# A change to a kernel

A Trainium2 kernel in Tile. Each change is traced through the code before it is run; then its result is given, and at the end why.

## The inputs

From the reference program:

~~~python
D_MODEL = 2048
BATCH = 1
SEQ = 256
DEPTH = 2
GRID_W = 64
CTX_LEN = 256
EPS = 1e-6
NA_HEADS = 16
NA_HEAD_DIM = 128
NA_WIDTH = NA_HEADS * NA_HEAD_DIM
NA_KH = 8
NA_KW = 16
SSD_HEAD_DIM = 64
SSD_WIDTH = D_MODEL
SSD_HEADS = SSD_WIDTH // SSD_HEAD_DIM
SSD_GROUPS = 8
SSD_HPG = SSD_HEADS // SSD_GROUPS
SSD_STATE = 128
SSD_CONV = 5
SSD_CHUNK = 128
SSD_XBC = SSD_WIDTH + 2 * SSD_GROUPS * SSD_STATE
SC_WIDTH = D_MODEL
SC_CONV = 3
MIX_WIDTH = NA_WIDTH + SSD_WIDTH
COL_Q = 0
COL_GATE_A = COL_Q + NA_WIDTH
COL_Z = COL_GATE_A + NA_WIDTH
COL_K = COL_Z + SSD_WIDTH
COL_V = COL_K + NA_WIDTH
COL_XBC = COL_V + NA_WIDTH
COL_DT = COL_XBC + SSD_XBC
EVEN_IN = COL_DT + 2 * SSD_HEADS
ODD_IN = 4 * SC_WIDTH
N_EVEN = (DEPTH + 1) // 2
N_ODD = DEPTH // 2
DEPTH_2 = 1
CHUNK = 64
Q_BLOCK = 128
HEAD_DIM = 128
D_MIX = D_MODEL
D_SB = D_MIX // 2
D_CH = D_MIX - D_SB
N_HEADS_SB = D_SB // HEAD_DIM
N_HEADS_CH = D_CH // HEAD_DIM
LEFT_CHUNKS = 8
BAND = LEFT_CHUNKS + 1
REL_CLIP = 256
def setup_inputs(seed=0):
    out = dict(first_inputs(seed))
    for name, value in second_inputs(seed + 1).items():
        if name != "x":
            out[name + "_2"] = value
    return out
def setup_inputs(seed=0):
    import zlib
    import numpy as np
    out = dict(_drawn_inputs(seed))
    spreads = {}
    factors = {'ctx': 2.874,
     'ssd_conv_b': 7.522,
     'ssd_d': 7.229,
     'ssd_norm_g': 4.451,
     'q_norm_g': 8.0,
     'k_norm_g': 8.0,
     'na_rpb': 8.0,
     'norm_g_2': 6.776,
     'q_norm_g_2': 8.0,
     'k_norm_g_2': 8.0,
     'rel_bias_2': 8.0}
    for name, (base, spread) in spreads.items():
        noise = np.random.default_rng([zlib.crc32(name.encode()), seed]).standard_normal(out[name].shape)
        drawn = base * np.exp(spread * noise) if base else spread * noise
        out[name] = jnp.asarray(drawn.astype(out[name].dtype))
    for name, factor in factors.items():
        out[name] = (out[name] * factor).astype(out[name].dtype)
    return out
~~~

## The kernel

This version passes the check below. Parts that the changes do not touch are left out, as marked.

~~~python
from collections import deque
from contextlib import ExitStack
from itertools import cycle
import concourse.bass as bass
import concourse.tile as tile
from concourse import mybir
from concourse._compat import with_exitstack
F32 = mybir.dt.float32
F32R = mybir.dt.float32r
ACTF = mybir.ActivationFunctionType
ALU = mybir.AluOpType
AXL = mybir.AxisListType
D = 2048
S = 256
KT = D // 128
EPS = 1e-6
NEG = -1e30
Q0, GA0, Z0, K0, V0, XBC0, DT0 = 0, 2048, 4096, 6144, 8192, 10240, 14336
@with_exitstack
def two_blocks(
    ctx: ExitStack,
    tc: tile.TileContext,
# ... lines 23 to 51 left out
):
    nc = tc.nc
    w_in = w_in[0]
    cst = ctx.enter_context(tc.tile_pool(name="cst", bufs=1))
    wk = ctx.enter_context(tc.tile_pool(name="wk", bufs=1))
    dram = ctx.enter_context(tc.tile_pool(name="dram", bufs=1, space=bass.MemoryType.DRAM))
    psp = ctx.enter_context(tc.tile_pool(name="psp", bufs=1, space=bass.MemoryType.PSUM))
    ACC, AUX = 5, 3
    def acc():
        return psp.tile([128, 512], F32, tag="acc", bufs=ACC, name="acc")
    def aux():
        return psp.tile([128, 512], F32, tag="aux", bufs=AUX, name="aux")
    TAGS = {"w8": (8, 2), "y8": (8, 4), "q4": (4, 1), "g4": (4, 1), "pa": (2, 2),
            "a2": (2, 2), "b2": (2, 2), "c2": (2, 2), "d2": (2, 2), "p2": (2, 2), "ac": (2, 1),
            "t1": (1, 2), "u1": (1, 2), "x1": (2, 2), "jk": (0.5, 1)}
    def work(shape, tag, dtype=F32):
        return wk.tile(shape, dtype, tag=tag, bufs=TAGS[tag][1], name=tag)
    def tap(name, ap):
        if taps is not None and name in taps:
            nc.sync.dma_start(out=taps[name], in_=ap)
    def act(out, in_, func=ACTF.Identity, **kw):
        nc.scalar.activation(out=out, in_=in_, func=func, **kw)
    def tt(out, a, b, op, eng=None):
        (eng or nc.vector).tensor_tensor(out=out, in0=a, in1=b, op=op)
    def ts(out, a, s1, op0, s2=None, op1=None):
        if op1 is None:
            nc.vector.tensor_scalar(out=out, in0=a, scalar1=s1, scalar2=None, op0=op0)
        else:
            nc.vector.tensor_scalar(out=out, in0=a, scalar1=s1, scalar2=s2, op0=op0, op1=op1)
    def stt(out, a, s, b, op0, op1):
        nc.vector.scalar_tensor_tensor(out=out, in0=a, scalar=s, in1=b, op0=op0, op1=op1)
    def flat(t):
        return t.rearrange("p a b -> p (a b)")
    def mm(o, lhsT, rhs, start=True, stop=True):
        nc.tensor.matmul(out=o, lhsT=lhsT, rhs=rhs, start=start, stop=stop, skip_group_check=True)
    def tr(o, src, idn=None):
        nc.tensor.transpose(out=o, in_=src, identity=ident if idn is None else idn)
    ADD, SUB, MUL, MAX = ALU.add, ALU.subtract, ALU.mult, ALU.max
    ident = cst.tile([128, 128], F32, name="ident")
    ones_r = cst.tile([128, 128], F32R, name="ones_r")
    ones = ones_r.bitcast(F32)
    mhalf = cst.tile([128, 16], F32, name="mhalf")
# ... lines 94 to 98 left out
    zer_one = cst.tile([128, 3], F32, name="zer_one")
    nc.gpsimd.memset(zer_one, 0.0)
    nc.gpsimd.memset(zer_one[:, 1:2], 1.0)
    def sel(name, keep, step, cm, op, fill, base=0):
        t = cst.tile([128, 128], F32, name=name)
        nc.gpsimd.memset(t, keep)
        nc.gpsimd.affine_select(out=t, in_=t, pattern=[[step, 128]], compare_op=op, fill=fill, base=base, channel_multiplier=cm)
        return t
    nc.gpsimd.affine_select(out=ident, in_=ident, pattern=[[-1, 128]], compare_op=ALU.not_equal, fill=1.0, base=0, channel_multiplier=1)
# ... lines 108 to 111 left out
    NR = 0
    for names, ap in ((("c",), r16(c[0])), (("cc",), r16(c_con)),
# ... lines 114 to 118 left out
        for i, nm in enumerate(names):
            col_of[nm] = NR + i * (n // len(names))
        rows.append((NR, ap, n))
        NR += n
    ends = [32] + list(range(160, NR, 128)) + [NR]
    vecs = cst.tile([128, NR], F32, name="vecs")
    x8 = [work([128, D], "y8") for _ in range(4)]
    def vcol(name, k=0, n=1):
        b = col_of[name] + k
        return vecs[:, b:b + n]
    cond = cst.tile([128, KT, 2], F32, name="cond")
    row_t = {}
    def load_rows(i):
        beg, end = ends[i - 1] if i else 0, ends[i]
        rt = work([end - beg, 128], ("t1", "c2", "u1", "u1", "jk")[i])
        for r0, ap, n in rows:
            a, b = max(r0, beg), min(r0 + n, end)
            if a < b:
                load = (nc.scalar if i == 1 else nc.sync).dma_start(out=rt[a - beg:b - beg, :], in_=ap[a - r0:b - r0, :])
                if i > 1:
                    tc.keep_in_program_order(load)
        row_t[i] = rt
    def turn_rows(i):
        beg, end = ends[i - 1] if i else 0, ends[i]
        rt = row_t[i]
        ps = aux()
        tr(ps[:, 0:end - beg], rt, ident[0:end - beg, 0:end - beg])
        nc.vector.tensor_copy(out=vecs[:, beg:end], in_=ps[:, 0:end - beg])
    load_rows(0)
    turn_rows(0)
    th = work([128, 32], "t1")
    act(th, vcol("c", 0, 32), ACTF.Tanh, scale=0.5)
    stt(th, th, 1.0, vcol("c", 0, 32), ADD, MUL)
    ts(cond, th.rearrange("p (j k) -> p k j", j=2), 0.5, MUL)
    def rstd_of(dst, ss, n, inv):
        v = wk.tile([128, 16], F32, tag="rs", bufs=4, name="rsv")
        ts(v[:, 0:n], ss, inv, MUL, EPS, ADD)
        tt(dst, v[:, 0:n], mhalf[:, 0:n], ALU.pow, nc.gpsimd)
    def load_raw(W, kt0, n, col0, ncol):
        raw = wk.tile([128, n, ncol], F32, tag="raw", bufs=4, name="raw")
        nc.sync.dma_start(out=raw, in_=W[kt0 * 128:(kt0 + n) * 128, col0:col0 + ncol].rearrange("(k p) c -> p k c", p=128))
        return raw
    def split(raw, shape, tag, bufs):
        h = wk.tile(shape, F32R, tag=tag + "h", bufs=bufs, name=tag + "h")
        l = wk.tile(shape, F32R, tag=tag + "l", bufs=bufs, name=tag + "l")
        nc.scalar.copy(out=h, in_=raw)
        tt(l, raw, h.bitcast(F32), SUB)
        return h, l
    gqk = cst.tile([128, 1], F32, name="gqk")
    gqk2 = cst.tile([128, 1], F32, name="gqk2")
    load_rows(1)
    turn_rows(1)
    def later_rows():
        for i in range(2, len(ends)):
            turn_rows(i)
        stt(gqk, vcol("q_g"), 128.0 ** -0.5, vcol("k_g"), MUL, MUL)
        stt(gqk2, vcol("q_g2"), 128.0 ** -0.5, vcol("k_g2"), MUL, MUL)
        for nm, n in (("conv_w", 160), ("conv_b", 32)):
            ts(vcol(nm, 0, n), vcol(nm, 0, n), 0.5, MUL)
    def token_norms():
        for j in range(4):
            src = (x if j < 2 else con)[0]
            nc.sync.dma_start(out=x8[j], in_=src[(j % 2) * 128:(j % 2) * 128 + 128, :])
        ss0 = cst.tile([128, 4], F32, name="ss0")
        rs0 = cst.tile([128, 4], F32, name="rs0")
        junk = work([128, D], "w8")
        for j in range(4):
            act(junk, x8[j], ACTF.Square, accum_out=ss0[:, j:j + 1])
            rstd_of(rs0[:, j:j + 1], ss0[:, j:j + 1], 1, 1.0 / D)
            ts(x8[j], x8[j], rs0[:, j:j + 1], MUL)
    class Tile_:
        def __init__(self, W, kt0, n, col0, ncol, use, split_=True, before=None, after=None, steps=1):
            self.src, self.use_, self.split_ = (W, kt0, n, col0, ncol), use, split_
            self.before, self.after, self.steps = before, after, steps
        raw = None
        def load(self):
            if self.raw is None:
                self.raw = load_raw(*self.src)
        def prep(self):
            self.w = split(self.raw, list(self.raw.shape), "w", 3) if self.split_ else self.raw
        def use(self):
            self.use_(self.w)
            self.raw = self.w = None
    class Pair(Tile_):
        def __init__(self, tag, kt0, n, col0, use):
            super().__init__(ada_w[0], kt0, n, col0, 512 // n, use, split_=False)
            self.tag = tag
        def load(self):
            W, kt0, n, col0, ncol = self.src
            if TAGS.get(self.tag, (4, 1))[0] == 2:
                self.raw = [work([128, 512], self.tag) for _ in range(2)]
            else:
                t = wk.tile([128, 2, 512], F32, tag="raw", bufs=4, name="raw") if self.tag == "raw" else work([128, 2, 512], self.tag)
                self.raw = [t[:, 0], t[:, 1]]
            for i in range(2):
                if n == 4:
                    src = W[kt0 * 128:(kt0 + 4) * 128, i * D + col0:i * D + col0 + ncol].rearrange("(k p) c -> p k c", p=128)
                else:
                    src = W[(kt0 + i) * 128:(kt0 + i + 1) * 128, 0:2 * D].rearrange("p (w c) -> p w c", w=2)[:, :, col0:col0 + ncol]
                nc.sync.dma_start(out=self.raw[i].rearrange("p (a c) -> p a c", c=ncol), in_=src)
    class Stacked(Tile_):
        def prep(self):
            self.w = w = wk.tile(list(self.raw.shape), F32R, tag="wh", bufs=3, name="wh")
            nc.scalar.copy(out=w[:, :, 0:64], in_=self.raw[:, :, 64:128])
            tt(w[:, :, 64:128], self.raw[:, :, 64:128], w[:, :, 0:64].bitcast(F32), SUB)
    LOADS, SPLITS, ROWS_AT = 10, 2, 74
    ADA_RING = ("a2", "raw", "b2", "pa", "raw", "p2")
    PARTS = {"k": list(range(0, 17, 2)), "v": list(range(0, 17, 2)), "q": [0, 4, 16], "g": [0, 16]}
    SLABS = [(1, "", ()), (1, "", ())] + [(2, "kv", (2, 6))] * 7
    AFTER, READY = "qqkv", 2
    LAST1, LAST2 = (256, 256), (256, 256)
    X_AT = 2
    urgent, normal = deque(), deque()
    def step(q, n=1):
        while q and n:
            try:
                next(q[0])
                n -= 1
            except StopIteration:
                q.popleft()
    def drain(q):
        while q:
            step(q)
    def run(items):
        for i in range(-LOADS, len(items)):
            if i == X_AT - LOADS:
                token_norms()
                for it in ahead:
                    it.load()
            if i == ROWS_AT:
                for r in range(2, len(ends)):
                    load_rows(r)
            if i == ROWS_AT + 8:
                later_rows()
            if i + LOADS < len(items):
                items[i + LOADS].load()
            if 0 <= i + SPLITS < len(items):
                items[i + SPLITS].prep()
            if i < 0:
                continue
            it = items[i]
            if it.before:
                it.before()
            it.use()
            if it.after:
                it.after()
            step(urgent, 1)
            step(normal, it.steps)
    def product(kind, W, kts, col0, ncol, ps, A, k_first, k_last, before=None, after=None, steps=1, n=None):
        n = n or 1024 // ncol
        kts = list(kts)
        items = []
        def use_of(grp):
            def use(w):
                wh, wl = w
                for j, p in enumerate(ps()):
                    for q, k in enumerate(grp):
                        ah, al = A(k)
                        st, sp = k == k_first, k == k_last
                        if kind == "N":
                            o, t0 = p
                            sl = slice(t0, t0 + 128)
                            mm(o, ah[:, sl], wh[:, q], st, False)
                            mm(o, ah[:, sl], wl[:, q], False, False)
                            mm(o, al[:, sl], wh[:, q], False, sp)
                        else:
                            o, b0, t0, t1 = p
                            sl = slice(j * 128, j * 128 + 128)
                            mm(o, wh[:, q, sl], ah[:, t0:t1], st and b0, False)
                            mm(o, wh[:, q, sl], al[:, t0:t1], False, False)
                            mm(o, wl[:, q, sl], ah[:, t0:t1], False, sp)
            return use
        for i in range(0, len(kts), n):
            grp = kts[i:i + n]
            items.append(Tile_(W, grp[0], len(grp), col0, ncol, use_of(grp), steps=steps))
        items[0].before, items[-1].after = before, after
        return items
    def once(make):
        got = []
        def get():
            if not got:
                got.append(make())
            return got[0]
        return get
    def nps(toks, ncol=512):
        return once(lambda: [(acc()[:, 0:ncol], 128 * k) for k in toks])
    def tps(nb):
        def make():
            tl = [acc() for _ in range(nb // 2)]
            return [(tl[b // 2][:, (b % 2) * 256:(b % 2) * 256 + 256], b % 2 == 0, 0, 256) for b in range(nb)]
        return once(make)
    def bps(nb):
        return once(lambda: [(acc(), True, 0, 512) for _ in range(nb)])
    def banks(ps):
        return [bass.AP(p[0].tensor, p[0].offset, [list(p[0].ap[0]), [1, 512]]) for p in ps()[::2]]
    ada = {}
    for nm in ("sh0", "sc0"):
        ada[nm] = cst.tile([128, KT, 2], F32, name=nm)
    for nm in ("sh1", "sc1"):
        ada[nm] = cst.tile([128, KT], F32, name=nm)
    gates, held = {}, []
    A0 = cst.tile([128, KT, 2], F32, name="A0")
    cond4 = work([128, 4, 32], "ac")
    nc.gpsimd.memset(cond4, 0.0)
    nc.gpsimd.tensor_copy(out=cond4[:, :, 0:2], in_=cond[:, 0:4])
    sel4 = cst.tile([128, 2], F32, name="sel4")
    nc.gpsimd.memset(sel4, 0.0)
    for q in range(4):
        nc.gpsimd.affine_select(out=sel4, in_=sel4, pattern=[[-1, 2]], compare_op=ALU.not_equal, fill=1.0, base=-32 * q, channel_multiplier=1)
    hT = [None] * KT
    def A_h(k):
        return hT[k]
    def modulated(ps, scale_col, shift_col):
        n = len(scale_col)
        h = work([128, n * 256], "c2")
        for j in range(n):
            sl = slice(j * 256, j * 256 + 256)
            if shift_col is None:
                act(h[:, sl], ps[:, sl], scale=scale_col[j])
            else:
                act(h[:, sl], ps[:, sl], scale=scale_col[j], bias=shift_col[j])
        return split(h, [128, n * 256], "a", 16)
    ADA_TAGS = cycle(ADA_RING)
    def ada0_slab(s, nk):
        box = {}
        n = nk * 128
        def use_of(i):
            def use(raw):
                if i == 0:
                    box["ps"] = aux()
                    box["raw"] = []
                box["raw"] += raw
                if i % nk < nk - 1:
                    return
                k0 = i // nk * 4
                for q in range(4):
                    k = k0 + q
                    lhsT, m = (cond4[:, q], 32) if k0 == 0 else (cond[:, k], 2)
                    if nk == 1:
                        for w in range(2):
                            mm(box["ps"][q * 32:q * 32 + m, w * n:w * n + n], lhsT, box["raw"][w][:, q * n:q * n + n], k0 == 0 and w == 0, k0 == 12)
                    else:
                        mm(box["ps"][q * 32:q * 32 + m], lhsT, box["raw"][q], k0 == 0, k0 == 12)
                box["raw"] = []
                if k0 == 12:
                    urgent.append(finish())
            return use
        def finish():
            row = work([128, 2 * n], "d2")
            act(row, box["ps"][:, 0:2 * n], ACTF.Copy)
            yield
            ps = aux()
            for b in range(2 * nk):
                mm(ps[:, b * 2:b * 2 + 2], row[:, b * 128:b * 128 + 128], sel4)
            ks = slice(s, s + nk)
            two = lambda ap: ap.unsqueeze(2).to_broadcast([128, nk, 2])
            for w, nm in enumerate(("sh0", "sc0")):
                tt(ada[nm][:, ks], ps[:, w * nk * 2:(w + 1) * nk * 2].rearrange("p (k j) -> p k j", j=2), two(vcol("b_" + nm, s, nk)), ADD)
            stt(A0[:, ks], ada["sc0"][:, ks], 1.0, two(vcol("ng0", s, nk)), ADD, MUL)
            for k in range(s, s + nk):
                ps = aux()
                for j in range(4):
                    tr(ps[:, j * 128:j * 128 + 128], x8[j][:, k * 128:k * 128 + 128])
                hT[k] = modulated(ps, [A0[:, k, j:j + 1] for j in range(2)], [ada["sh0"][:, k, j:j + 1] for j in range(2)])
                yield
        return [Pair(next(ADA_TAGS), i * 4 // nk, 4 // nk, s * 128, use_of(i)) for i in range(4 * nk)]
    def ada_later(layer, part, nm):
        gate = part == 2
        def use_of(blk, q, box):
            def use(raw):
                if q == 0:
                    box["a"] = a = work([128, 512], "ac")
                    if gate:
                        nc.gpsimd.memset(a, 0.0)
                        nc.sync.dma_start(out=a[0:1], in_=ada_b[layer:layer + 1, 2 * D + blk * 512:2 * D + blk * 512 + 512])
                a = box["a"]
                for k2 in range(2):
                    k = q * 2 + k2
                    if k == 0 and not gate:
                        ts(a, raw[:, k2], cond[:, k, 0:1], MUL)
                    else:
                        stt(a, raw[:, k2], cond[:, k, 0:1], a, MUL, ADD)
                if q == 7:
                    (held if nm == "g0" and blk == 0 else urgent).append(close(blk, a))
            return use
        def close(blk, a):
            yield
            ps = aux()
            if gate:
                if nm not in gates:
                    gates[nm] = work([128, 4, 512], "w8")
                h, l = [work([128, 512], "a2", F32R) for _ in range(2)]
                nc.scalar.copy(out=h, in_=a)
                tt(l, a, h.bitcast(F32), SUB)
                yield
                mm(ps, ones_r, h, True, False)
                mm(ps, ones_r, l, False, True)
                act(gates[nm][:, blk], ps, ACTF.Copy)
            else:
                for b in range(4):
                    mm(ps[:, b:b + 1], a[:, b * 128:b * 128 + 128], ones[:, 0:1])
                tt(ada[nm][:, blk * 4:blk * 4 + 4], ps[:, 0:4], vcol("b_" + nm, blk * 4, 4), ADD)
            yield
        blocks = []
        for blk in range(4):
            box = {}
            blocks.append([Tile_(ada_w[layer], q * 2, 2, part * D + blk * 512, 512, use_of(blk, q, box), split_=False, steps=0) for q in range(8)])
        return blocks
    def mixed(items, more, every):
        out_ = []
        for i, it in enumerate(items):
            out_.append(it)
            if more and i % every == every - 1:
                out_.append(more.pop(0))
        return out_
    nwin = cst.tile([128, 64], F32, name="nwin")
    nc.gpsimd.memset(nwin, 0.0)
    for hf in range(2):
        m = nwin[64 * hf:64 * hf + 64]
        nc.gpsimd.affine_select(out=m[:, 0:48], in_=m[:, 0:48], pattern=[[1, 48]], compare_op=ALU.is_ge, fill=NEG, base=8 - 63, channel_multiplier=1)
        nc.gpsimd.affine_select(out=m[:, 16:64], in_=m[:, 16:64], pattern=[[-1, 48]], compare_op=ALU.is_ge, fill=NEG, base=7 - 16 + 63, channel_multiplier=-1)
    up_eq = sel("up_eq", 1.0, 1, -1, ALU.is_ge, 0.0)
    dn_eq = sel("dn_eq", 1.0, -1, 1, ALU.is_ge, 0.0)
    up_st = sel("up_st", 1.0, 1, -1, ALU.is_gt, 0.0)
    dn_st = sel("dn_st", 1.0, -1, 1, ALU.is_gt, 0.0)
    neg_dn = sel("neg_dn", 0.0, 1, -1, ALU.is_ge, NEG)
    neg_up = sel("neg_up", 0.0, -1, 1, ALU.is_ge, NEG)
    ntri = sel("ntri", -1.0, -1, 1, ALU.is_ge, 0.0)
    nones = cst.tile([128, 128], F32, name="nones")
    nc.gpsimd.memset(nones, -1.0)
    yT = []
    def y_tile(kt):
        while kt // 8 >= len(yT):
            yT.append(work([128, 8, 256], "y8"))
        return yT[kt // 8][:, kt % 8, :]
    def y_pairs(hs):
        def get(p):
            if p not in hs:
                t = yT[p // 4][:, (p % 4) * 2:(p % 4) * 2 + 2, :]
                hs[p] = split(flat(t), [128, 512], "a", 16)
            return hs[p]
        def A(k):
            return tuple(t[:, (k % 2) * 256:(k % 2) * 256 + 256] for t in get(k // 2))
        A.get = get
        return A
    def reversed_blocks(ap, n):
        return bass.AP(ap.tensor, ap.offset + n - 1, [list(ap.ap[0]), [n, 256 // n], [-1, n]])
    def softmax_rows(sc, nm):
        rsum = wk.tile([128, 1], F32, tag="rsum", bufs=4, name="rsum")
        act(sc, sc, ACTF.Exp, bias=nm, accum_out=rsum)
        rr = wk.tile([128, 1], F32, tag="rr", bufs=4, name="rr")
        nc.vector.reciprocal(out=rr, in_=rsum)
        ts(sc, sc, rr, MUL)
    def scored(parts):
        mx = -3.0e38
        for dst, ps, bias in parts:
            m = wk.tile([128, 1], F32, tag="mx", bufs=4, name="mx")
            nc.vector.tensor_tensor_reduce(out=dst, in0=ps, in1=bias, scale=1.0, scalar=mx, op0=ADD, op1=MAX, accum_out=m)
            mx = m
        nm = wk.tile([128, 1], F32, tag="nmx", bufs=4, name="nmx")
        ts(nm, mx, -1.0, MUL)
        return nm
    def head_normed(dst, ps, scale=1.0):
        ssq = wk.tile([128, 4], F32, tag="ssq", bufs=4, name="ssq")
        r4 = wk.tile([128, 4], F32, tag="r4", bufs=4, name="r4")
        if ps is not None:
            act(dst, ps, ACTF.Copy, scale=scale)
        for h in range(4):
            jk = work([128, 128], "jk")
            act(jk, dst[:, h * 128:h * 128 + 128], ACTF.Square, accum_out=ssq[:, h:h + 1])
        rstd_of(r4, ssq, 4, 1.0 / 128)
        d3 = dst.rearrange("p (h e) -> p h e", h=4)
        tt(d3, d3, r4.unsqueeze(2).to_broadcast([128, 4, 128]), MUL)
    def silu_T(dst, ps):
        act(dst, ps, ACTF.Tanh, scale=0.5)
        stt(dst, dst, 1.0, ps, ADD, MUL)
        ts(dst, dst, 0.5, MUL)
    def na_items(g):
        t = {}
        kp, vp, qp, gp = nps(range(4)), nps(range(4)), nps(range(2)), tps(4)
        def k_done():
            t["k"] = work([128, 4, 512], "w8")
            for j in range(4):
                head_normed(t["k"][:, j], kp()[j][0])
        def v_done():
            t["v"] = work([128, 4, 512], "y8")
            for j in range(4):
                act(t["v"][:, j], vp()[j][0], ACTF.Copy)
        def q_done():
            t["q"] = work([128, 2, 512], "q4")
            for j in range(2):
                head_normed(t["q"][:, j], qp()[j][0])
        def g_done():
            t["g"] = work([128, 4, 256], "g4")
            for b, bank in enumerate(banks(gp)):
                silu_T(flat(t["g"][:, 2 * b:2 * b + 2]), bank)
            na_heads(g, t)
# ... lines 516 to 519 left out
    def na_heads(g, t):
        for h4 in range(4):
            normal.append(na_head(g * 4 + h4, h4, t["k"], t["v"], t["q"], t["g"]))
    def na_parts():
        t = {}
        def k_done(bk):
            for i, bank in enumerate(bk):
                d = t["k"][:, i]
                if PARTS["k"] != [0, 16]:
                    tt(d, bank, d, ADD)
                else:
                    act(d, bank, ACTF.Copy)
                head_normed(d, None)
        def q_done(bk):
            for i, bank in enumerate(bk):
                d = t["q"][:, i]
                if len(PARTS["q"]) > 2:
                    tt(d, bank, d, ADD)
                else:
                    act(d, bank, ACTF.Copy)
                head_normed(d, None)
        def v_done(bk):
            part = t["v"]
            t["v"] = work([128, 4, 512], "y8")
            for i, bank in enumerate(bk):
                tt(t["v"][:, i], bank, part[:, i], ADD)
        def g_done(bk):
            for i, bank in enumerate(bk):
                d = flat(t["g"][:, 2 * i:2 * i + 2])
                if len(PARTS["g"]) > 2:
                    tt(bank, bank, d, ADD)
                silu_T(d, bank)
            na_heads(0, t)
# ... lines 553 to 569 left out
        for nm, kind, col0, make, shape, tag, done in (
                ("k", "N", K0, lambda: nps(range(4)), [128, 4, 512], "w8", k_done),
                ("q", "N", Q0, lambda: nps(range(2)), [128, 2, 512], "q4", q_done),
                ("v", "N", V0, lambda: nps(range(4)), [128, 4, 512], "w8", v_done),
                ("g", "T", GA0, lambda: tps(4), [128, 4, 256], "g4", g_done)):
# ... lines 575 to 606 left out
        def scores(t):
            ps = aux()
            tq = slice(t * 128, t * 128 + 128)
            mm(ps, qh[:, tq], kh, True, False)
            mm(ps, qh[:, tq], kl, False, False)
            mm(ps, ql[:, tq], kh, False, True)
            s = work([128, 512], "a2")
            o = 128 * (1 - t)
            nm = scored([(s[:, 0:256], ps[:, 0:256], b[:, o:o + 256]),
                         (s[:, 256:512], ps[:, 256:512], zer_one[:, 0:1].to_broadcast([128, 256]))])
            softmax_rows(s, nm)
            sc.append(s)
        def turned(t):
            ps = aux()
            for j in range(4):
                tr(ps[:, j * 128:j * 128 + 128], sc[t][:, j * 128:j * 128 + 128])
            p = work([128, 512], "p2")
            act(p, ps, ACTF.Copy)
            pT.append(p)
# ... lines 626 to 645 left out
            def use(w):
                if i == 0:
                    box["ps"] = acc()
                ps = box["ps"]
                for q in range(8):
                    k = i * 8 + q
                    ah, al = A_h(k)
                    mm(ps, w[:, q], ah, k == 0, False)
                    mm(ps[0:64], w[:, q, 0:64], al, False, k == 15)
                if i == 1:
                    normal.append(ssd_dt(ps))
            return use
        return [Stacked(w_in, i * 8, 8, DT0 - 64, 128, use_of(i)) for i in range(2)]
    def ssd_dt(pd):
# ... lines 660 to 667 left out
        na = cst.tile([128, 64], F32, name="na")
# ... lines 669 to 675 left out
        dt = cst.tile([128, 4, 64], F32, name="dt")
# ... lines 677 to 697 left out
        F, B = slice(0, 32), slice(32, 64)
        ncs = cst.tile([128, 2, 64], F32, name="ncs")
        ecs = cst.tile([128, 2, 64], F32, name="ecs")
        etot = cst.tile([128, 2, 64], F32, name="etot")
        te = cst.tile([128, 4, 64], F32, name="te")
        cs_d = dram.tile([2, 64, 128], F32, name="cs_d")
# ... lines 704 to 731 left out
        dsk = cst.tile([128, 32], F32, name="dsk")
        nc.scalar.dma_start(out=dsk, in_=ssd_d[0].partition_broadcast(128))
        sd.update(dt=dt, ncs=ncs, ecs=ecs, etot=etot, te=te, cs_d=cs_d, dsk=dsk)
        yield
    def conv_silu(dst, ps, blk, nseq):
        src = work([128, nseq, 256], "pa")
        act(src, ps.rearrange("p (s t) -> p s t", s=nseq), ACTF.Copy)
        u = work([128, nseq, 256], "a2")
        act(u, src, scale=vcol("conv_w", 64 + blk), bias=vcol("conv_b", blk))
        for k in (0, 1, 3, 4):
            o, i = max(0, 2 - k), max(0, k - 2)
            n = 256 - abs(k - 2)
            stt(u[:, :, o:o + n], src[:, :, i:i + n], vcol("conv_w", k * 32 + blk), u[:, :, o:o + n], MUL, ADD)
        act(dst, u, ACTF.Tanh)
        stt(dst, dst, 1.0, u, ADD, MUL)
    def tr4(dst, src):
        ps = aux()
        for j in range(4):
            tr(ps[:, j * 128:j * 128 + 128], src[:, j * 128:j * 128 + 128])
        act(dst, ps.rearrange("p (j q) -> p j q", j=4), ACTF.Copy)
    def conv_turned(ps, blk, tag, dst):
        t = work([128, 2, 256], tag)
        conv_silu(t, ps, blk, 2)
        return t, lambda: tr4(dst, flat(t))
    def ssd_items(sg_i):
        t = dict(BT=[], CT=[])
        xp, zp, cp, bp = bps(4), nps(range(2)), tps(2), bps(2)
        def x_chain():
            turns = []
            for b in range(4):
                turns.append(conv_turned(xp()[b][0], sg_i * 4 + b, "d2", t["xN"][:, :, b * 128:b * 128 + 128])[1])
                yield
                if b:
                    turns[b - 1]()
                yield
            yield
            turns[3]()
            yield
        def x_done():
            t["xN"] = work([128, 4, 512], "w8")
            urgent.append(x_chain())
        def z_done():
            t["sz"] = work([128, 2, 512], "g4")
            for j in range(2):
                silu_T(t["sz"][:, j], zp()[j][0])
        def c_chain():
            for b in range(2):
                cT = work([128, 1, 256], "t1")
                conv_silu(cT, cp()[b][0], 24 + sg_i * 2 + b, 1)
                t["CT"].append(cT)
            yield
# ... lines 783 to 796 left out
        def b_done():
            t["bN"] = work([128, 2, 4, 128], "q4")
            urgent.append(b_chain())
        return [product("T", w_in, range(16), XBC0 + sg_i * 512, 512, xp, A_h, 0, 15, after=x_done),
                product("N", w_in, range(16), Z0 + sg_i * 512, 512, zp, A_h, 0, 15, after=z_done),
                product("T", w_in, range(16), XBC0 + 3072 + sg_i * 256, 256, cp, A_h, 0, 15, after=lambda: urgent.append(c_chain())),
                product("T", w_in, range(16), XBC0 + 2048 + sg_i * 256, 256, bp, A_h, 0, 15, after=b_done)]
    def ssd_scan(sg_i, gi, BT, BN, CT, xN, sz):
# ... lines 805 to 809 left out
        def weighted(*jd):
            xw = work([128, 2, 256], "x1")
            for i, (j, d) in enumerate(jd):
                tt(r4(xw[:, i]), r4(xs[:, j]), bc(sd["te"][:, j, hd(d)]), MUL, nc.gpsimd)
            return xw
        def decays(q):
            E = []
# ... lines 817 to 820 left out
                for r in range(4):
                    o = d * 32 + g * 4 + r
                    act(e[:, r], e[:, r], ACTF.Exp, bias=sd["ncs"][:, q, o:o + 1])
                tt(e, e, bc(sd["dt"][:, q, hd(d)], 128), MUL)
                E.append(e)
            tt(E[0], E[0], E[1], ADD, nc.gpsimd)
            return E
        E = decays(0)
        st = [work([128, 2, 256], "p2") for _ in range(2)]
        xw = [weighted((2, d), (3, d)) for d in range(2)]
        yield
        ps = aux()
        for d in range(2):
            for j in range(2):
                mm(ps[:, d * 256:d * 256 + 256], BN[:, 2 + j], xw[d][:, j], j == 0, j == 1)
        act(flat(st[0]), ps, ACTF.Copy)
        xw = weighted((0, 0), (1, 1))
        yield
        ps = aux()
        for d in range(2):
            mm(ps[:, d * 256:d * 256 + 256], BN[:, d], xw[:, d])
            hn = st[1][:, d]
            tt(r4(hn), r4(st[0][:, d]), bc(sd["etot"][:, d, hd(d)]), MUL)
            tt(hn, hn, ps[:, d * 256:d * 256 + 256], ADD)
        for q in range(2):
            sl = slice(q * 128, q * 128 + 128)
            py = aux()
            mm(py[:, 0:128], flat(BT)[:, sl], flat(CT)[:, sl])
            w = E[0]
            tt(w, w, py[:, 0:128].unsqueeze(1).to_broadcast([128, 4, 128]), MUL)
            yield
            pi = aux()
            for d in range(2):
                mm(pi[:, d * 256:d * 256 + 256], flat(CT)[:, sl], st[0 if q == d else 1][:, d])
            it = flat(E[1]).rearrange("p (d r e) -> p d r e", d=2, r=4)
            ev = sd["ecs"][:, q].rearrange("p (d h) -> p d h", d=2)[:, :, g * 4:g * 4 + 4]
            tt(it, pi.rearrange("p (d r e) -> p d r e", d=2, r=4), ev.unsqueeze(3).to_broadcast([128, 2, 4, 64]), MUL)
            y = work([128, 256], "u1")
            tt(r4(y), r4(xs[:, q]), bc(sd["dsk"][:, g * 4:g * 4 + 4]), MUL, nc.gpsimd)
            tt(r4(y), r4(y), it[:, 0], ADD, nc.gpsimd)
            yield
            for r in range(4):
                mm(py[:, 256 + r * 64:320 + r * 64], w[:, r], xs[:, q, r * 64:r * 64 + 64])
            tt(y, y, py[:, 256:512], ADD)
            tt(r4(y), r4(y), it[:, 1], ADD)
            tap(f"y{g}_{q}", y)
            tt(y, y, sz[:, q, gi * 256:gi * 256 + 256], MUL)
            ssq = wk.tile([128, 1], F32, tag="ssg", bufs=4, name="ssg")
            rg = wk.tile([128, 1], F32, tag="rg", bufs=4, name="rg")
            act(it[:, 0].rearrange("p r e -> p (r e)"), y, ACTF.Square, accum_out=ssq)
            rstd_of(rg, ssq, 1, 1.0 / 256)
            ts(y, y, rg, MUL)
            if q == 0:
                E = decays(1)
            yield
            yield
            ps = aux()
            for b in range(2):
                tr(ps[:, b * 128:b * 128 + 128], y[:, b * 128:b * 128 + 128])
            for b in range(2):
                act(y_tile(16 + g * 2 + b)[:, sl], ps[:, b * 128:b * 128 + 128], ACTF.Copy, scale=vcol("ssd_g", g * 2 + b))
        yield
    def out_items(W, nkt, A, evac, parts, before_part=None, behind=None, last=(512,)):
        items = []
        allk = [k for p in parts for k in p]
        k0, k1 = allk[0], allk[-1]
        cols_ = [(0, 512), (512, 512), (1024, 512)]
        for n in last:
            cols_.append((sum(cols_[-1]), n))
        for groups in (cols_[:2], *([g] for g in cols_[2:])):
            ps = {g: nps(range(2), g[1]) for g in groups}
            for pi, part in enumerate(parts if len(groups) > 1 else [allk]):
                for g in groups:
                    new = product("N", W, part, *g, ps[g], A, k0, k1)
                    if g[0] == 0 and before_part and pi in before_part:
                        new[0].before = before_part[pi]
                    if pi == len(parts) - 1 or len(groups) == 1:
                        def done(g=g, ps=ps, i=cols_.index(g)):
                            for j in range(2):
                                evac(i, slice(g[0], sum(g)), j, ps[g]()[j][0])
                            if behind:
                                urgent.append(behind(*g))
                        new[-1].after = done
                    items += new
        return items
    def residual(gate, src, dst, ss):
        def evac(i, sl, j, ps):
            if gate is not None:
                t = work([128, sl.stop - sl.start], "c2")
                tt(t, ps, flat(gates[gate])[:, sl], MUL)
                ps = t
            d = dst(j, sl)
            tt(d, ps, src(j, sl), ADD)
            if ss is not None:
                act(t, d, ACTF.Square, accum_out=ss[:, j, i:i + 1])
            return d
        return evac
    def next_h(xs, ss, name, scale, shift):
        tot = cst.tile([128, 2], F32, name="tot" + name)
        r = cst.tile([128, 2], F32, name="r" + name)
        hs = []
        def prepare():
            nc.vector.reduce_sum(out=tot, in_=ss, axis=AXL.X)
            rstd_of(r, tot, 2, 1.0 / D)
            for b4 in range(4):
                xn = work([128, 2, 512], "w8")
                for j in range(2):
                    ts(xn[:, j], xs()[j][:, b4 * 512:b4 * 512 + 512], r[:, j:j + 1], MUL)
                for b2 in range(2):
                    ps = aux()
                    for b in range(2):
                        for j in range(2):
                            tr(ps[:, b * 256 + j * 128:b * 256 + j * 128 + 128], xn[:, j, (b2 * 2 + b) * 128:(b2 * 2 + b) * 128 + 128])
                    k = b4 * 4 + b2 * 2
                    hs.append(modulated(ps, [scale(k), scale(k + 1)], None if shift is None else [shift(k), shift(k + 1)]))
        return prepare, lambda k: tuple(t[:, (k % 2) * 256:(k % 2) * 256 + 256] for t in hs[k // 2])
    def scaled_h(xs, ss, name, scale):
        box, hs = {}, [None] * 8
        def columns(col0, ncol):
            yield
            for p in range(col0 // 256, (col0 + ncol) // 256):
                ps = aux()
                for b in range(2):
                    for j in range(2):
                        tr(ps[:, b * 256 + j * 128:b * 256 + j * 128 + 128], xs()[j][:, (2 * p + b) * 128:(2 * p + b) * 128 + 128])
                hs[p] = modulated(ps, [scale(2 * p), scale(2 * p + 1)], None)
                yield
        def factors():
            tot = cst.tile([128, 2], F32, name="tot" + name)
            box["r"] = r = cst.tile([128, 2], F32, name="r" + name)
            nc.vector.reduce_sum(out=tot, in_=ss, axis=AXL.X)
            rstd_of(r, tot, 2, 1.0 / D)
            yield
            rb = work([128, 2, 128], "t1")
            for j in range(2):
                ts(rb[:, j], ones, r[:, j:j + 1], MUL)
            yield
            ps = aux()
            for j in range(2):
                mm(ps[:, j * 128:j * 128 + 128], rb[:, j], ident)
            box["R"] = work([128, 256], "u1")
            act(box["R"], ps[:, 0:256], ACTF.Copy)
            yield
        return columns, factors, box, lambda k: tuple(t[:, (k % 2) * 256:(k % 2) * 256 + 256] for t in hs[k // 2])
    items = []
    first = na_parts()
    ahead = first["k"][:1]
    s = 0
    for nk, names, at in SLABS:
        sl_ = ada0_slab(s, nk)
        for i, (nm, p) in enumerate(zip(names, at)):
            sl_.insert(p + i, first[nm].pop(0))
        items += sl_
        s += nk
    assert s == 16
    for i, nm in enumerate(AFTER):
        it = first[nm].pop(0)
        if i == READY:
            it.before = lambda: drain(urgent)
        items.append(it)
    v1, g1 = first["q"], first["g"]
    more = sum(ada_later(1, 0, "sh1") + ada_later(1, 1, "sc1"), [])
    gate_blocks = ada_later(0, 2, "g0")
    more += gate_blocks.pop(0)
    EVERY = (1, 1, 2, 2)
    items += mixed(v1, more, 1) + mixed(g1, more, 2)
    items += dt_items()
    for g in range(1, 4):
        grp = na_items(g)
        for it, every in zip(grp, EVERY):
            items += mixed(it, more, every)
    assert not more
    for s_i in range(4):
        items += sum(ssd_items(s_i), [])
    x1 = []
    def x_src(j, sl):
        t = work([128, sl.stop - sl.start], "d2")
        nc.scalar.dma_start(out=t, in_=x[0][j * 128:j * 128 + 128, sl])
        return t
    def x1_dst(j, sl):
        if not x1:
            x1.extend(work([128, D], "y8") for _ in range(2))
        return x1[j][:, sl]
    ya, yb = list(range(16)), list(range(16, 32))
    ss1 = cst.tile([128, 2, 3 + len(LAST1)], F32, name="ss1")
    def all_first():
        drain(urgent)
        drain(normal)
        for i, y in enumerate(yT):
            tap(f"yT{i}", y)
    new = out_items(w_out[0], 32, y_pairs({}), residual("g0", x_src, x1_dst, ss1), [ya, yb], {1: all_first}, last=LAST1)
    new[1].before = lambda: urgent.extend(held)
    more = sum(gate_blocks, [])
    items += mixed(new, more, 2)
    assert not more
    A1 = cst.tile([128, KT], F32, name="A1")
    prep1, h1 = next_h(lambda: x1, ss1, "1", lambda k: A1[:, k:k + 1], lambda k: ada["sh1"][:, k:k + 1])
    def start_sc():
        for j in range(2):
            tap(f"x1_{j}", x1[j])
        stt(A1, ada["sc1"], 1.0, vcol("ng1", 0, 16), ADD, MUL)
        prep1()
        yT.clear()
        y_tile(15)
    more = sum(ada_later(1, 2, "g1"), [])
    for j in range(4):
        t = {}
        cgp, hvp, ggp, bgp = tps(4), tps(4), tps(4), tps(4)
        def cg_done(cgp=cgp, t=t):
            t["cg"] = [work([128, 2, 256], "b2") for _ in range(2)]
            for b, bank in enumerate(banks(cgp)):
                act(flat(t["cg"][b]), bank, ACTF.Copy)
        def hv_done(hvp=hvp, t=t, j=j):
            t["cv"] = work([128, 4, 256], "q4")
            for b, bank in enumerate(banks(hvp)):
                u = work([128, 2, 256], "pa")
                tt(u, bank.rearrange("p (s t) -> p s t", s=2), t["cg"][b], MUL)
                for e in range(2):
                    blk = j * 4 + b * 2 + e
                    o = t["cv"][:, b * 2 + e]
                    act(o, u[:, e], ACTF.Copy, scale=vcol("sc_cw", 16 + blk))
                    stt(o[:, 1:256], u[:, e, 0:255], vcol("sc_cw", blk), o[:, 1:256], MUL, ADD)
                    stt(o[:, 0:255], u[:, e, 1:256], vcol("sc_cw", 32 + blk), o[:, 0:255], MUL, ADD)
        def gg_done(ggp=ggp, t=t):
            t["g"] = work([128, 4, 256], "g4")
            for b, bank in enumerate(banks(ggp)):
                o = flat(t["g"][:, 2 * b:2 * b + 2])
                silu_T(o, bank)
                tt(o, o, flat(t["cv"][:, 2 * b:2 * b + 2]), MUL)
        def bg_done(bgp=bgp, t=t, j=j):
            for b, bank in enumerate(banks(bgp)):
                kt = j * 4 + b * 2
                dst = yT[kt // 8][:, kt % 8:kt % 8 + 2, :]
                tt(flat(dst), bank, flat(t["g"][:, 2 * b:2 * b + 2]), MUL)
        for off, p_, done in ((2048, cgp, cg_done), (4096, hvp, hv_done), (6144, ggp, gg_done), (0, bgp, bg_done)):
            new = product("T", sc_in[0], range(16), off + j * 512, 512, p_, h1, 0, 15, after=done)
            if j == 0 and off == 2048:
                new[0].before = start_sc
            items += mixed(new, more, 3)
    assert not more
    ss2 = cst.tile([128, 2, 4], F32, name="ss2")
    x1_at = lambda j, sl: x1[j][:, sl]
    columns2, factors2, norm2, h2 = scaled_h(lambda: x1, ss2, "2", lambda k: vcol("ng2", k))
    items += out_items(sc_out[0], 16, y_pairs({}), residual("g1", x1_at, x1_at, ss2), [list(range(12)), list(range(12, 16))], behind=columns2)
    sec = {}
    def start_second():
        for j in range(2):
            tap(f"x2_{j}", x1[j])
        urgent.append(factors2())
        yT.clear()
        y_tile(15)
        sec["cb"] = [work([128, 384], "pa") for i in range(2)]
        for t in sec["cb"]:
            nc.gpsimd.memset(t[64:128, 64:128], NEG)
            nc.gpsimd.memset(t[64:128, 320:384], NEG)
        sec["neg"] = m = work([128, 384], "ac")
        nc.gpsimd.memset(m, 0.0)
        for o in (0, 256):
            nc.gpsimd.affine_select(out=m[:, o:o + 128], in_=m[:, o:o + 128], pattern=[[1, 128]], compare_op=ALU.is_gt, fill=NEG, base=0, channel_multiplier=-1)
    def by_R(dst, bank, by=1.0):
        two = lambda ap: ap.rearrange("p (s t) -> p s t", s=2)
        stt(two(dst), two(bank), by, norm2["R"].unsqueeze(1).to_broadcast([128, 2, 256]), MUL, MUL)
    def ch_items(hf):
        base = 4096 + hf * 512
        t = {}
        qp, kp, vp, gp = nps(range(2)), nps(range(2)), nps(range(2)), tps(4)
        def q_done():
            t["qk"] = work([128, 2, 2, 512], "w8")
            for j in range(2):
                head_normed(t["qk"][:, 0, j], qp()[j][0], norm2["r"][:, j:j + 1])
        def k_done():
            for j in range(2):
                head_normed(t["qk"][:, 1, j], kp()[j][0], norm2["r"][:, j:j + 1])
        def v_done():
            t["v"] = work([128, 2, 512], "q4")
            for j in range(2):
                act(t["v"][:, j], vp()[j][0], ACTF.Copy, scale=norm2["r"][:, j:j + 1])
        def g_done():
            t["g"] = work([128, 4, 256], "g4")
            for b, bank in enumerate(banks(gp)):
                by_R(bank, bank)
                silu_T(flat(t["g"][:, 2 * b:2 * b + 2]), bank)
            for h4 in range(4):
                normal.append(ch_head(hf * 4 + h4, h4, t["qk"][:, 0], t["qk"][:, 1], t["v"], t["g"]))
# ... lines 1105 to 1108 left out
    def ch_head(h, h4, qn, kn, vn, sg):
        hs = slice(h4 * 128, h4 * 128 + 128)
        b = sec["cb"][h % 2]
        R = lambda off, n, w: bass.AP(rel_rev.tensor, h * 320 + off, [[1, n], [1, w]])
# ... lines 1113 to 1147 left out
        def qk_done(i, p_):
            def done():
                if i == 0:
                    t["qk"] = work([128, 2, 4, 256], "w8")
                for b, bank in enumerate(banks(p_)):
                    by_R(flat(t["qk"][:, i, 2 * b:2 * b + 2]), bank, 128.0 ** -0.5 if i == 0 else 1.0)
            return done
        def v_done():
            t["v"] = work([128, 2, 512], "q4")
            for j in range(2):
                act(t["v"][:, j], vp()[j][0], ACTF.Copy, scale=norm2["r"][:, j:j + 1])
        def g_done():
            t["g"] = work([128, 4, 256], "g4")
            for b, bank in enumerate(banks(gp)):
                by_R(bank, bank)
                silu_T(flat(t["g"][:, 2 * b:2 * b + 2]), bank)
            for h4 in range(4):
                normal.append(sb_head(hf * 4 + h4, h4, t["qk"][:, 0], t["qk"][:, 1], t["v"], t["g"]))
# ... lines 1166 to 1200 left out
    second[0].before = start_second
    items += second
    add2 = residual(None, x1_at, lambda j, sl: work([128, sl.stop - sl.start], "d2"), None)
    def last_evac(i, sl, j, ps):
        nc.sync.dma_start(out=out[0][j * 128:j * 128 + 128, sl], in_=add2(i, sl, j, ps))
    def all_second():
        drain(urgent)
        drain(normal)
    early = [0, 1, 2, 3, 8, 9, 10, 11, 12, 13, 14, 15]
    items += out_items(w_out2[0], 16, y_pairs({}), last_evac, [early, [4, 5, 6, 7]], {1: all_second}, last=LAST2)
    run(items)
_INS = [
    "x", "c", "ctx", "c_ctx", "ada_w", "ada_b", "norm_g", "na_ssd_w_in", "ssd_conv_w", "ssd_conv_b", "ssd_a_log",
# ... lines 1214 to 1216 left out
_OUTS = [((1, 256, 2048), "float32")]
def kernel(**inputs):
# ... lines 1219 to 1225 left out
    for name in _INS:
# ... lines 1227 to 1231 left out
        args.append(nc.dram_tensor(f"in_{name}_dram", a.shape, _mybir.dt.from_np(a.dtype), kind="ExternalInput").ap())
    for i, (shape, dtype) in enumerate(_OUTS):
        dt = _mybir.dt.from_np(_np.dtype(dtype))
        args.append(nc.dram_tensor(f"out_{i}_dram", shape, dt, kind="ExternalOutput").ap())
# ... lines 1236 to 1241 left out
~~~

## The check

Each version is built for the chip and then run in the instruction-level simulator with its race detector on. The run must end, and the outputs must be finite and agree with the reference within bounds. A version can fail by a data race, a semaphore race, a deadlock, NaN or inf, wrong values, a read of memory that it has not written, or a refusal by the build. The simulator fills memory that was never written with NaN and refuses most reads of bytes that still belong to an earlier tile. Tile gives a tile its slot at its first write; tiles of one tag take their slots in the order in which the code first writes them, while other ready work may be reordered; a deadlock over slots is found when the kernel is built.

## Change 1, to the kernel above

~~~diff
--- before.py
+++ after.py
@@ -1001,7 +1001,7 @@
         if not x1:
             x1.extend(work([128, D], "y8") for _ in range(2))
         return x1[j][:, sl]
-    ya, yb = list(range(16)), list(range(16, 32))
+    ya, yb = list(range(28)), list(range(28, 32))
     ss1 = cst.tile([128, 2, 3 + len(LAST1)], F32, name="ss1")
     def all_first():
         drain(urgent)
@@ -1010,9 +1010,8 @@
             tap(f"yT{i}", y)
     new = out_items(w_out[0], 32, y_pairs({}), residual("g0", x_src, x1_dst, ss1), [ya, yb], {1: all_first}, last=LAST1)
     new[1].before = lambda: urgent.extend(held)
-    more = sum(gate_blocks, [])
-    items += mixed(new, more, 2)
-    assert not more
+    items += mixed(new[:28], gate_blocks[0], 3) + mixed(new[28:44], gate_blocks[1], 2) + mixed(new[44:], gate_blocks[2], 2)
+    assert not sum(gate_blocks, [])
     A1 = cst.tile([128, KT], F32, name="A1")
     prep1, h1 = next_h(lambda: x1, ss1, "1", lambda k: A1[:, k:k + 1], lambda k: ada["sh1"][:, k:k + 1])
     def start_sc():
~~~

### Trace

1. The diff, in order.
   - Hunk 1: `ya, yb` becomes 0..27 and 28..31. It moves the `all_first` callback and the point where pairs 8..13 of `yT` are split (tags `y8`, `ah`, `al`; four `acc` banks are held across both parts).
   - Hunk 2: the single `mixed(new, more, 2)` over 24 gate items becomes three calls over `new[:28]`, `new[28:44]` and `new[44:]`, with `gate_blocks[0]`, `[1]` and `[2]`. It touches the order of the `raw` loads, the `ac` accumulators and the writes of `gates["g0"]` (tag `w8`). The assert now sums the lists.

2. Length and layout of `new`. `cols_` becomes (0,512), (512,512), (1024,512), (1536,256), (1792,256), because `LAST1` is (256,256). `n = n or 1024 // ncol` gives 2 for 512 columns and 4 for 256.
   - Part 0: 14 items per group, indices 0..13 and 14..27.
   - Part 1: two per group, 28..29 and 30..31.
   - Column 1024: 16 items, 32..47.
   - Column 1536: 8 items, 48..55. Column 1792: 8 items, 56..63.

   The total is 64, so slices at 28 and 44 are in range. The `all_first` callback sits on index 28.

3. Do the first and last k still open and close each bank? `k0, k1` are `allk[0]`, `allk[-1]`, so 0 and 31. `start` is set only at k=0 and `stop` at k=31. The two halves of the sum stay in the same `nps` banks, so the accumulation flags are intact.

4. Are pairs 8..13 written before they are split? Pair 8 is split at index 8 and pair 13 at index 13, both before `all_first`. The writers are `act(y_tile(16 + g * 2 + b)...)` in `ssd_scan`, with g=0..5. A scan has 11 yields, so two take about 22 steps; each sg has 8+8+4+4=24 items, each stepping `normal` once. The scans of sg 2 therefore have up to 24 items of sg 3 plus 12 out items. Gate items have `steps=0` and add none. The backlog from `na_head` and the queueing in `b_chain` stand in left-out lines, so this margin stays open.

5. Gate block 1 (columns 512..1023). `gate_blocks.pop(0)` took block 0, so `gate_blocks[0]` is block 1. With `i % 3 == 2` its eight items follow indices 2, 5, ..., 23. `close` goes to `urgent`, and `all_first` at 28 drains it at the latest. The evacuation of that group is at 31, so the write comes first.

6. Gate block 2 (columns 1024..1535). Insertions follow 29, 31, ..., 43. At the eighth item, `step(urgent, 1)` reaches the first yield; index 44 makes h and l; index 45 runs the two matmuls and `act(gates[nm][:, blk], ps, ACTF.Copy)`, if `urgent` holds nothing else. The evacuation is at 47. That closes with about two items to spare.

7. Gate block 3 (columns 1536..2047). In `mixed(new[44:], gate_blocks[2], 2)`, local i=1 is index 45 and local i=15 is index 59. The eight items follow 45, 47, 49, 51, 53, 55, 57, 59. `if q == 7` appends `close` only after 59, and its `act` comes about two items later.

   Who reads block 3 first? The after of index 55 is `done` for (1536,256). It calls `evac(3, slice(1536,1792), ...)`, whose line is `tt(t, ps, flat(gates[gate])[:, sl], MUL)`. Columns 1536..1791 of the flattened [4,512] tile lie in `gates["g0"][:, 3]`. At index 55 only the q=0..4 items have run; even q=5 follows it. No `close` for block 3 exists, so nothing has written those bytes under this tile.

   Would a dependency move the read later? Dependencies come from earlier accesses in traced order, so the later `act` becomes a write after this read and cannot supply it. In the old order, 24 insertions at every second item ended after index 47, ahead of 55, so the old text had the writer first.

8. What do the bytes hold? `gates["g0"]` is `work([128, 4, 512], "w8")`, with two rotating slots already used by `junk`, `t["k"]` and `t["xN"]`. Blocks 0..2 are written, while the quarter for block 3 still holds an earlier tile's data. The stated check refuses such a read.

9. The remaining asserts: the three lists have 9, 8 and 10 places for 8 items each, and `mixed` pops them from the lists themselves. `sum(gate_blocks, [])` is therefore empty and the build passes that line.

10. Weighing. Step 4 leaves a possible early read of `yT`, of the same kind. Step 7 is certain on every schedule, since traced order puts the reader at 55 and the writer beyond 59. The forecast is a read of bytes of `gates["g0"]` that this tile never had written.

Verdict before the run: it reads memory that it has not written, or goes out of bounds (chance of passing: 3 in 100).

### Result

The version read memory that it had not written, or went out of bounds.

~~~text
RuntimeError: Attempt to read data for sbuf tensor w8_10553 (id: 1735) accessed memory that's potentially conflicting with
  - w8_8759 (line 68, id: 1477)
~~~

## Trying a fix

Step 7 found it: `w8_10553` is `gates["g0"]`, read at index 55 before block 3 is written, and `w8_8759` is an earlier tenant. The `2` over `new[44:]` sets it off. Block 3 must close before 55; a stride of 1 does that.

~~~diff
--- before.py
+++ after.py
@@ -1011,5 +1011,5 @@
     new = out_items(w_out[0], 32, y_pairs({}), residual("g0", x_src, x1_dst, ss1), [ya, yb], {1: all_first}, last=LAST1)
     new[1].before = lambda: urgent.extend(held)
-    items += mixed(new[:28], gate_blocks[0], 3) + mixed(new[28:44], gate_blocks[1], 2) + mixed(new[44:], gate_blocks[2], 2)
+    items += mixed(new[:28], gate_blocks[0], 3) + mixed(new[28:44], gate_blocks[1], 2) + mixed(new[44:], gate_blocks[2], 1)
     assert not sum(gate_blocks, [])
     A1 = cst.tile([128, KT], F32, name="A1")
~~~

Block 3's eight items now follow 44 to 51. Its `close` is queued after 51, splits `a` at 52 and writes the gate at 53, before 55. The single `ac` slot is reused after 44, where block 2's `close` has already read it. The denser `raw` loads match `mixed(v1, more, 1)`. A hidden early read of `yT` remains possible, but the reported fault lies later in the code. Chance of passing: 90 in 100.

The patched version passed the check.

The pass confirms that block 3's gate write had to precede item 55, and that pairs 8 to 13 of `yT` are written before they are split. The patched version was not run on a chip. The patch cures the order in the code and keeps the change's parts and slices; it gives up the wider spacing of block 3's loads. The spacing still depends on the counts: `close` writes at 53, with only 54 between it and the reader.

## Why change 1 failed

The rule comes from the check: most reads of bytes that still belong to an earlier tile are refused, and this multiply's read is one of them. A dependency that Tile draws from the accesses cannot wait for a write traced later. Before the change, block 3's last item followed item 47, so its `act` was traced before item 55.

The code shows a chip would be harmed (not run): the multiply would use leftover data as the gate.

The trace in hindsight. The forecast was right, and step 7 decided it.

Step 4 has a slip, "plus 12 out items": pair 13, of g=5, is split at item 13, so 13 out items step before it; 12 holds for pair 12. Its doubt rested partly on left-out lines. The patched version closes it: it keeps `ya` up to 27, splits the same pairs before `all_first`, and passed.

To carry over. When interleaved work items that produce a tile are re-paced against the items that consume it, compute for each block the item at which its final write is issued, generator steps included, and compare it with the first reader, remembering that the `after` callback runs before that item's `step`.
